# A change to a kernel

A Trainium2 kernel in raw Bass. Each change is traced through the code before it is run; then its result is given, and at the end why.

## The inputs

From the reference program:

~~~python
D_MODEL = 1024
BATCH = 1
SEQ = 256
DEPTH = 1
GRID_W = 64
CTX_LEN = 256
HG_HEADS = 4
HG_DK = 128
HG_DV = 128
GLA_HEADS = 4
GLA_DK = 64
GLA_DV = 128
GLA_GATE_RANK = 16
GLA_GATE_NORM = 16.0
HG_KW = HG_HEADS * HG_DK
HG_VW = HG_HEADS * HG_DV
GLA_KW = GLA_HEADS * GLA_DK
GLA_VW = GLA_HEADS * GLA_DV
D_MIX = HG_VW + GLA_VW
CHUNK = 64
PEER_HEADS = 8
PEER_NKEYS = 128
PEER_EXPERTS = PEER_NKEYS * PEER_NKEYS
PEER_DQ = 256
PEER_TOPK = 16
PEER_BLOCK = 128
ALPHA = (2.0 * DEPTH) ** 0.25
BETA = (8.0 * DEPTH) ** -0.25
EPS = 1e-6
LB_FLOOR = 1e-30
IN_SPLITS = (HG_KW, HG_KW, HG_KW, HG_VW, HG_VW, GLA_KW, GLA_KW, GLA_VW, GLA_VW, GLA_GATE_RANK, GLA_GATE_RANK)
D_IN = sum(IN_SPLITS)
IN_SPLIT_POINTS = [int(p) for p in np.cumsum(IN_SPLITS)[:-1]]
DEPTH_2 = 2
Q_BLOCK = 128
D_MIX_2 = D_MODEL
LRU_WIDTH = D_MIX_2 // 2
LRU_BLOCKS = 8
LRU_BLOCK_W = LRU_WIDTH // LRU_BLOCKS
CONV_W = 4
RG_C = 8.0
ATTN_WIDTH = D_MIX_2 - LRU_WIDTH
DIFF_HEADS = 4
DIFF_DH = DIFF_VDIM // 2
def setup_inputs(seed=0):
    out = dict(first_inputs(seed))
    for name, value in second_inputs(seed + 1).items():
        if name != "x":
            out[name + "_2"] = value
    return out
def setup_inputs(seed=0):
    import zlib
    import numpy as np
    out = dict(_drawn_inputs(seed))
    spreads = {}
    factors = {'ctx': 3.005,
     'c_ctx': 3.117,
     'b_ada': 3.127,
     'b_gk': 8.0,
     'hg_norm': 8.0,
     'gla_norm': 8.0,
     'ln1_g_2': 3.965,
     'ln2_g_2': 2.983,
     'gate_a_b_2': 8.0,
     'gate_x_b_2': 8.0,
     'lam_q1_2': 8.0,
     'lam_k1_2': 4.793,
     'lam_k2_2': 3.232,
     'subln_g_2': 8.0,
     'final_g_2': 2.889}
    for name, (base, spread) in spreads.items():
        noise = np.random.default_rng([zlib.crc32(name.encode()), seed]).standard_normal(out[name].shape)
        drawn = base * np.exp(spread * noise) if base else spread * noise
        out[name] = __import__('jax').numpy.asarray(drawn.astype(out[name].dtype))
    for name, factor in factors.items():
        out[name] = (out[name] * factor).astype(out[name].dtype)
    return out
~~~

## The kernel

This version passes the check below. Parts that the changes do not touch are left out, as marked.

~~~python
import math
from contextlib import ExitStack
import numpy as np
import concourse.bass as bass
from concourse import mybir
F32 = mybir.dt.float32
F32R = mybir.dt.float32r
I32 = mybir.dt.int32
U32 = mybir.dt.uint32
ALU = mybir.AluOpType
ACT = mybir.ActivationFunctionType
AX = mybir.AxisListType
P = 128
D = 1024
C = D // P
N = 256
NC = 256
L = N + NC
U = 4
# ... lines 20 to 39 left out
EXPERTS = 8
MORE = 3
WIDE = 2048
ROUNDS = EXPERTS + MORE
# ... lines 44 to 53 left out
    at, out = 0, {}
# ... lines 55 to 61 left out
    def __init__(self, sem):
        self.sem = sem
        self.base = 0
    def at(self, k):
        return self.base + k
    def passed(self, k):
        self.base += k
class Steps:
    def __init__(self, eng, count, start=0):
        self.eng, self.count, self.k, self.start = eng, count, 0, start
# ... lines 72 to 75 left out
class Core:
    def __init__(self, nc, ctx):
        self.nc, self.ctx = nc, ctx
        self.counts = {}
        self.spare = []
        self.norms = 0
        self.bank = [ctx.enter_context(nc.psum_tensor(f"bank{i}", [P, 512], F32)) for i in range(8)]
        self.slot = [ctx.enter_context(nc.sbuf_tensor(f"slot{u}", [P, C, P], F32)) for u in range(U)]
        self.landed = [self.count(f"tile_landed_{u}") for u in range(U)]
        self.tiles_used = self.count("tiles_used")
        self.bank_free = self.count("bank_free")
        self.pair_free = self.count("pair_free")
    def sb(self, ctx, name, shape, dt=F32):
        return ctx.enter_context(self.nc.sbuf_tensor(name, shape, dt))
# ... lines 90 to 97 left out
        for count, k in reached:
# ... lines 99 to 108 left out
    used, free = core.tiles_used, core.bank_free
# ... lines 110 to 112 left out
        def _(sp):
            if rounds > 1:
                with sp.Fori(1, rounds) as i:
                    for u in range(U):
                        sp.wait_ge(used.sem, used.at(1 - U) + i * U + u)
                        core.load_tile(sp, u, tiles(i * U + u))
            for u in range(U):
                sp.wait_ge(used.sem, used.at(T - U + u + 1))
                if next_tiles is not None:
                    core.load_tile(sp, u, next_tiles(u))
        @block.tensor
        def _(pe):
            with pe.Fori(0, rounds) as i:
                for u in range(U):
                    pe.wait_ge(core.landed[u].sem, core.landed[u].at(16) + i * 16)
                    pe.wait_ge(free.sem, free.at(u + 1) + i * U)
                    products(pe, i * U + u, u).then_inc(used.sem, 1)
        @block.vector
        def _(dve):
            with dve.Fori(0, rounds) as i:
                for u in range(U):
                    dve.wait_ge(used.sem, used.at(u + 1) + i * U)
                    evacuate(dve, i * U + u, u).then_inc(free.sem, 1)
# ... lines 136 to 139 left out
class Split:
    def __init__(self, core, ctx, name, source, n):
        self.source = source
        self.high, self.low = (core.sb(ctx, f"{name}_{part}", [P, C, n], F32R) for part in ("high", "low"))
        self.made = False
class Halver:
    def __init__(self, core, ctx, name):
        self.core = core
        self.tile_hi, self.tile_lo = (core.sb(ctx, f"{name}_tile_{part}", [P, 2, C, P], F32R) for part in ("high", "low"))
        self.hi_ready, self.lo_ready, self.hi_used, self.moving_split, self.low_split = (
            core.count(n) for n in ("tile_high_ready", "tile_low_ready", "tile_high_used", "moving_high", "moving_low"))
    def credit(self, act):
        act.sem_inc(self.hi_used.sem, 2)
        act.sem_inc(self.lo_ready.sem, 2)
    def high(self, act, place, i):
        core, u = self.core, place % U
# ... lines 156 to 160 left out
        core, slot = self.core, self.core.slot[place % U]
# ... lines 162 to 167 left out
        core, nc, skip = self.core, self.core.nc, not (opens and closes)
# ... lines 169 to 181 left out
    def split_high(self, act, split):
        for c in range(C):
            self.core.nc.scalar.activation(split.high[:, c, :], split.source[:, c, :], ACT.Copy).then_inc(self.moving_split.sem, 1)
    def split_low(self, dve, split):
        for c in range(C):
            dve.wait_ge(self.moving_split.sem, self.moving_split.at(c + 1))
            self.core.nc.vector.tensor_tensor(split.low[:, c, :], split.source[:, c, :], split.high[:, c, :].bitcast(F32), ALU.subtract)\
                .then_inc(self.low_split.sem, 1)
    def passed(self, tiles, split_moving):
        self.hi_ready.passed(tiles)
        self.hi_used.passed(tiles + 2)
        self.lo_ready.passed(tiles + 2)
        self.moving_split.passed(C if split_moving else 0)
        self.low_split.passed(C if split_moving else 0)
def project_split(core, halver, tiles, T, split, lo, n, evacuate, next_tiles):
    used, free = core.tiles_used, core.bank_free
    rounds = T // U
    fresh = not split.made
    split.made = True
# ... lines 201 to 203 left out
        def _(sp):
            if rounds > 1:
                with sp.Fori(1, rounds) as i:
                    for u in range(U):
                        halver.reload(sp, u, i, tiles(i * U + u))
            if next_tiles is not None:
                for u in range(U):
                    halver.reload(sp, T + u, 0, next_tiles(u))
        @block.scalar
        def _(act):
            halver.credit(act)
            if fresh:
                halver.split_high(act, split)
            with act.Fori(0, rounds) as i:
                for u in range(U):
                    halver.high(act, u, i)
        @block.tensor
        def _(pe):
            if fresh:
                pe.wait_ge(halver.low_split.sem, halver.low_split.at(C))
            with pe.Fori(0, rounds) as i:
                for u in range(U):
                    pe.wait_ge(free.sem, free.at(u + 1) + i * U)
                    halver.products(pe, u, i, lambda c: core.bank[u][:, 0:n], cut(split.high), cut(split.low), True, True)
# ... lines 228 to 259 left out
    mean_ready, centred, squared = core.count("mean_ready"), core.count("centred"), core.count("squared")
    var_ready, std_ready = core.count("var_ready"), core.count("std_ready")
    scaled, shifted, own = core.count("scaled"), core.count("shifted"), core.count("norm_vector_steps")
# ... lines 263 to 267 left out
        def _(pe):
            if centre:
                for c in range(C):
                    last = nc.tensor.matmul(mean[:, 0:n], core.avg[:], x[:, c, 0:n], start=(c == 0), stop=(c == C - 1))
                last.then_inc(mean_ready.sem, 1)
            for c in range(C):
                pe.wait_ge(squared.sem, squared.at(c + 1))
                last = nc.tensor.matmul(var[:, 0:n], core.avg[:], sq[:, c, 0:n], start=(c == 0), stop=(c == C - 1))
            last.then_inc(var_ready.sem, 1)
# ... lines 277 to 315 left out
    shifted.passed(sum(C for g in groups if g[3] is not None))
def kernel_program(nc, a):
    with ExitStack() as ctx:
        core = Core(nc, ctx)
        vec = core.sb(ctx, "vec", [P, NVEC])
        const = core.sb(ctx, "const", [P, 4, P])
        core.avg = core.sb(ctx, "avg", [P, P])
        core.avg_head = core.sb(ctx, "avg_head", [P, P])
        core.zeros = core.sb(ctx, "zeros", [P, P])
        core.vcols = lambda name: vec[:, COLS[name][0]:COLS[name][0] + COLS[name][1]]
        core.col = lambda name, j: vec[:, COLS[name][0] + j:COLS[name][0] + j + 1]
        core.ident = const[:, 0, :]
        core.rot = const[:, 1, :]
        core.iota = const[:, 2, :]
        core.before = const[:, 3, :]
        core.x1 = core.sb(ctx, "x1", [P, C, N])
        core.mod = core.sb(ctx, "mod", [P, 48, 2])
        core.mod2 = core.sb(ctx, "mod2", [P, DEPTH_2 * 48, 1])
        core.c2s = core.sb(ctx, "c2s", [P, C, 1])
        core.gain = core.sb(ctx, "gain", [P, DEPTH_2, 2, C])
        core.rate = core.sb(ctx, "lru_rate", [P, DEPTH_2, 2, 4])
        first_mixer(core, a, vec, const)
        retrieval(core, a)
        core.h = core.sb(ctx, "h", [P, C, N])
# ... lines 340 to 348 left out
def front(core, ctx, a, vec, const):
# ... lines 350 to 353 left out
    high, low, tile_hi, tile_lo = 0, 16, 32, 40
    Z, LA, ZT, K, Q, H, LAT, MASK, ACC, SMALL = 48, 72, 96, 114, 138, 144, 160, 168, 172, 176
    V = tile_hi
    def at(name, kb, shape, dt=F32):
        return nc.alloc_sbuf_tensor_at(name, shape, dt, offset=arena + int(kb * KB))
# ... lines 359 to 402 left out
    T = len(TILES)
    HALVED = 12
# ... lines 405 to 411 left out
    S = core.count
# ... lines 413 to 419 left out
    silued, mean_ready, centred, squared, var_ready, std_ready, rooted, normal, column, modded = (S(n) for n in (
        "vector_silu", "mean_ready", "centred", "squared", "var_ready", "std_ready", "opening_root", "normalised", "mod_columns_made", "mod_added"))
    turned = S("h_by_columns_made")
    h_made, h_high, h_low = S("h_made"), S("moving_high"), S("moving_low")
    hi_ready, lo_ready, hi_used, used, emptied = (S(n) for n in (
# ... lines 425 to 458 left out
    with nc.Block() as block:
# ... lines 460 to 512 left out
        def _(act):
            def tile_high(n):
                u = n % SLOTS
                act.wait_ge(core.landed[u].sem, 16 * (n // SLOTS + 1))
                if n >= 2:
                    act.wait_ge(hi_used.sem, n - 1)
                    act.wait_ge(lo_ready.sem, n - 1)
                nc.scalar.activation(w_hi[:, n % 2], core.slot[u][:], ACT.Copy).then_inc(hi_ready.sem, 1)
# ... lines 521 to 918 left out
        def _(pe):
# ... lines 920 to 954 left out
            def first_pair():
# ... lines 956 to 1132 left out
class CentredParts:
    def __init__(self, core, ctx_sb, name, x, out, gain, shift, banks):
        self.core, self.x, self.out, self.gain, self.shift = core, x, out, gain, shift
        self.mean, self.var = (b[:, 0:N] for b in banks)
        self.xc, self.sq = ctx_sb(f"{name}_centred", [P, C, N]), ctx_sb(f"{name}_squares", [P, C, N])
        self.std, self.rstd = (ctx_sb(f"{name}_{part}", [P, N]) for part in ("std", "rstd"))
        self.mean_ready, self.centred, self.squared, self.var_ready, self.std_ready, self.inverted, self.scaled, self.shifted = (
            core.count(f"{name}_{part}") for part in ("mean_ready", "centre_done", "square_done", "var_done", "std_done", "inverse_done", "scale_done", "shift_done"))
    def tensor_mean(self, pe, c):
        ins = self.core.nc.tensor.matmul(self.mean, self.core.avg[:], self.x[:, c, :], start=(c == 0), stop=(c == C - 1))
# ... lines 1143 to 1171 left out
    def passed(self):
        for count, k in ((self.mean_ready, 1), (self.centred, C), (self.squared, C), (self.var_ready, 1), (self.std_ready, 1), (self.inverted, 1),
                         (self.scaled, C), (self.shifted, C)):
            count.passed(k)
def mixer_to_query(core, a, mix, h, within, halver, split, qt):
# ... lines 1177 to 1187 left out
    loaded, late_loaded, doubled, used, added = core.count("residual_loaded"), core.count("late_out_loaded"), core.count("residual_scaled"), core.tiles_used, core.count("residual_gated")
    tile = [core.slot[t] for t in range(U)] + late
    free, T = core.bank_free, 16
    rounds = T // U
    split.made = True
# ... lines 1193 to 1196 left out
    with nc.Block() as block:
        @block.sync
        def _(sp):
            sp.dma_start(xl[:], a["x"][:, :, NC:L]).then_inc(loaded.sem, 16)
            for t in range(U, C):
                sp.dma_start(tile[t][:].rearrange("p c m -> p (c m)"), a["w_out"][t]).then_inc(late_loaded.sem, 16)
            for u in range(U):
                sp.wait_ge(used.sem, out_used(u + 1))
                core.load_tile(sp, u, a["w_query"][u])
            with sp.Fori(1, rounds) as i:
                for u in range(U):
                    halver.reload(sp, u, i, a["w_query"][i * U + u])
            for u in range(U):
                halver.reload(sp, T + u, 0, a["peer_u"][u])
        @block.tensor
        def _(pe):
# ... lines 1213 to 1215 left out
            def project_two():
# ... lines 1217 to 1220 left out
                for c in range(C):
                    pe.wait_ge(halver.low_split.sem, halver.low_split.at(c + 1))
                    for u in range(2):
# ... lines 1224 to 1226 left out
                        low = nc.tensor.matmul(out, halver.tile_lo[:, u, c, :], split.high[:, c, :], start=False, stop=(c == C - 1))
# ... lines 1228 to 1283 left out
        def _(dve):
# ... lines 1285 to 1287 left out
            def low(c):
                dve.wait_ge(two.shifted.sem, two.shifted.at(c + 1))
                nc.vector.tensor_tensor(split.low[:, c, :], h[:, c, :], split.high[:, c, :].bitcast(F32), ALU.subtract).then_inc(halver.low_split.sem, 1)
# ... lines 1291 to 1326 left out
    for count, k in ((loaded, 16), (late_loaded, 16 * (C - U)), (doubled, C), (used, T), (free, T), (added, C)):
# ... lines 1328 to 1337 left out
EARLY_IN_SPREAD = 12
EARLY = EARLY_IN_CHOICE + EARLY_IN_SPREAD
STAGES = 3
def retrieval(core, a):
    nc = core.nc
    early = nc.dram_tensor("early_activations", [P, EARLY * N], F32, kind="Internal").ap()
    with ExitStack() as ctx:
        sb = lambda name, shape, dt=F32: core.sb(ctx, name, shape, dt)
        with ExitStack() as cg:
            side = core.sb(cg, "picked_or_ada", [P, D])
            picked = side[:, 0:3 * N].rearrange("p (j n) -> p j n", j=3)
            split = Split(core, cg, "h", None, N)
# ... lines 1350 to 1369 left out
def choose(core, a, h, qt, picked, stage, early, within):
# ... lines 1371 to 1373 left out
    at, names = 0, {}
    sets = []
    for tt in range(2):
        at = next(places)
# ... lines 1378 to 1387 left out
        core.count(x) for x in ("keys_loaded", "keys_scored", "choose_vector_steps", "choice_exp", "choice_ready",
                                "choice_turned", "choice_kept", "scores_kept"))
    used, geled = core.tiles_used, core.count("early_gelu")
# ... lines 1391 to 1394 left out
    with nc.Block() as block:
# ... lines 1396 to 1443 left out
        def _(dve):
            steps = Steps(dve, own)
            def pick(tt, s, s_rest, v, vi, vif, cand, cand_rest, top, pos, rc, rcf, last_row, abf, hit, out, tot):
# ... lines 1447 to 1475 left out
                row, place = rcf[:, 0, :], rcf[:, 1, :]
# ... lines 1477 to 1520 left out
    for count, k in ((scored, 8), (own, n_own.pop()), (scores_kept, 8), (expd, 2), (ready, 4), (turned, 2), (kept, 2), (used, TE), (geled, TE)):
# ... lines 1522 to 1527 left out
def spread_weights(core, ctx, a, h, picked, picked_room, weights, stage, early):
# ... lines 1529 to 1532 left out
    R = EARLY_IN_SPREAD // STAGES
# ... lines 1534 to 1539 left out
    used, geled = core.tiles_used, core.count("early_gelu")
# ... lines 1541 to 1562 left out
        def _(dve):
            dve.sem_inc(made.sem, W)
            nc.vector.tensor_scalar(minus, picked[:, 2, :], -1.0, None, ALU.mult).then_inc(negated.sem, 1)
            with dve.Fori(0, R) as i:
                for k in range(G):
                    w, t0 = k % W, i * (G * B) + k * B
                    dve.wait_ge(made.sem, made.at(k + 1) + i * G)
                    nc.vector.tensor_tensor(one_a[:, w], iota_b, first_keys(t0), ALU.is_equal).then_inc(marked.sem, 1)
                    for j in range(B - 1):
                        nc.vector.tensor_scalar(one_b[:, w, j, :], core.iota, picked[:, 1, bass.ds(t0 + j, 1)],
                                                picked[:, 2, bass.ds(t0 + j, 1)], ALU.is_equal, ALU.mult).then_inc(marked.sem, 1)
# ... lines 1574 to 1642 left out
def experts(core, ctx, a, weights, split, side, early):
# ... lines 1644 to 1650 left out
    used = core.tiles_used
    geled, weighed, weigh_steps, act_high = (core.count(n) for n in ("expert_gelu", "expert_weighed", "weigh_steps", "act_high_made"))
    halver = Halver(core, ctx, "expert")
# ... lines 1654 to 1656 left out
    S = DEPTH_2 * 6
# ... lines 1658 to 1667 left out
    with nc.Block() as block:
# ... lines 1669 to 1835 left out
        def _(dve):
            lower = lambda place, i: halver.lower(dve, place, i)
            def weigh(w, n, source, tile, i=0):
                dve.wait_ge(act_high.sem, act_high.at(n - 1) + i) if not isinstance(n, int) or n >= 2 else None
                dve.wait_ge(weighed.sem, weighed.at(n - 1) + i) if not isinstance(n, int) or n >= 2 else None
                row = weights[:, :, bass.ds(tile, 1)].rearrange("p t o -> p (t o)")
# ... lines 1842 to 1856 left out
            def add_tile(t, g=0):
# ... lines 1858 to 1862 left out
                row, by = slots[t % 2][:], core.c2s[:, c, :]
# ... lines 1864 to 1929 left out
def second_block(core, a):
    nc = core.nc
    with ExitStack() as ctx:
        sb = lambda name, shape, dt=F32: core.sb(ctx, name, shape, dt)
        cos = sb("cos", [P, N])
        sin = sb("sin", [P, N])
        hide = sb("hide", [P, 2, N])
        lam = sb("lam", [P, DEPTH_2, 1])
        x = core.x1
        router = sb("router_w", [P, C, EXPERTS])
# ... lines 1940 to 1958 stand in the diff
    def tensor(self, pe):
        for c in range(C):
            pe.wait_ge(self.squared.sem, self.squared.at(c + 1))
            last = self.core.nc.tensor.matmul(self.var, self.core.avg[:], self.sq[:, c, :], start=(c == 0), stop=(c == C - 1))
        last.then_inc(self.var_ready.sem, 1)
    def vector(self, dve):
        nc = self.core.nc
        dve.wait_ge(self.std_ready.sem, self.std_ready.at(1))
        nc.vector.reciprocal(self.rstd[:], self.std[:]).then_inc(self.inverted.sem, 1)
        dve.wait_ge(self.inverted.sem, self.inverted.at(1))
# ... lines 1969 to 1974 stand in the diff
                ready(c)
            self.core.nc.scalar.activation(self.sq[:, c, :], self.x[:, c, :], ACT.Square).then_inc(self.squared.sem, 1)
    def scalar(self, act):
        nc = self.core.nc
        act.wait_ge(self.var_ready.sem, self.var_ready.at(1))
# ... lines 1980 to 1989 stand in the diff
        self.added = core.count("ffn_added")
    def tensor(self, pe):
        pass
    def vector(self, dve):
        dve.wait_ge(self.core.tiles_used.sem, self.products)
# ... lines 1995 to 1997 left out
    def scalar(self, act):
        self.first.squares(act, lambda c: act.wait_ge(self.added.sem, self.added.at(c + 1)))
    def passed(self):
        self.added.passed(C)
class FromExperts:
    def __init__(self, core, x, first, room):
        self.core, self.x, self.first = core, x, first
        self.by_token = room[:, 0:2 * D // N, :].rearrange("p (t k) n -> p t (k n)", t=2)
        self.kept_0, self.kept_1, self.turned, self.joined, self.mean_ready, self.centred, self.squared, self.var_ready = (core.count(n) for n in (
            "retrieved_kept_0", "retrieved_kept_1", "retrieved_turned", "retrieved_joined", "retrieved_mean", "retrieved_centred",
            "retrieved_squared", "retrieved_variance"))
        self.rooted, self.inverted, self.scaled, self.moved, self.gained, self.rated, self.rate_steps = (core.count(n) for n in (
            "retrieved_root", "retrieved_inverse", "retrieved_scaled", "retrieved_moved", "gains_ready", "lru_rate_scalar", "lru_rate_steps"))
        self.gamma, self.beta = core.vcols("ln_gamma1"), core.vcols("ln_beta1")
# ... lines 2012 to 2070 left out
    def scalar(self, act):
        core, nc, x = self.core, self.core.nc, self.x
        for half in range(2):
            out, bank = self.part(0, half)
            nc.scalar.activation(out, bank, ACT.Copy).then_inc(self.kept_0.sem, 1)
# ... lines 2076 to 2080 left out
        nc.scalar.activation(core.rate[:, :, 1, :], core.rate[:, :, 1, :], ACT.Ln, bias=core.col("one", 0)).then_inc(self.rated.sem, 1)
        for c in range(C):
            act.wait_ge(self.centred.sem, self.centred.at(c + 1))
            nc.scalar.activation(self.first.sq[:, c, :], x[:, c, :], ACT.Square).then_inc(self.squared.sem, 1)
        act.wait_ge(self.var_ready.sem, self.var_ready.at(1))
        nc.scalar.activation(self.first.std[:], self.first.var, ACT.Sqrt, bias=core.col("eps", 0)).then_inc(self.rooted.sem, 1)
        for c in range(C):
            act.wait_ge(self.scaled.sem, self.scaled.at(c + 1))
            nc.scalar.activation(self.first.sq[:, c, :], x[:, c, :], ACT.Square, bias=self.beta[:, c:c + 1]).then_inc(self.first.squared.sem, 1)
    def passed(self):
        for count, k in ((self.kept_0, 2), (self.kept_1, 2), (self.turned, 4), (self.joined, C), (self.mean_ready, 1), (self.centred, C), (self.squared, C),
                         (self.var_ready, 1), (self.rooted, 1), (self.inverted, 1), (self.scaled, C), (self.moved, C), (self.gained, 4), (self.rated, 3),
# ... lines 2093 to 2104 stand in the diff
        a, sem = self.a, self.loaded.sem
        sp.dma_start(self.row[:], a["pos"].rearrange("(o n) -> o n", o=1).broadcast_to([P, N])).then_inc(sem, 16)
        sp.dma_start(self.col[:], a["pos_cols"]).then_inc(sem, 16)
        sp.dma_start(self.lv[:], a["lam_rows"].broadcast_to([P, DEPTH_2, 4, DH])).then_inc(sem, 16)
    def vector(self, dve):
        nc, ang, turns = self.core.nc, self.ang, self.turns
# ... lines 2111 to 2140 left out
    def scalar(self, act):
        nc = self.core.nc
        act.wait_ge(self.angle.sem, self.angle.at(1))
        nc.scalar.activation(self.sin[:], self.ang[:], ACT.Sin).then_inc(self.done.sem, 1)
        nc.scalar.activation(self.turns[:], self.ang[:], ACT.Abs).then_inc(self.done.sem, 1)
        act.wait_ge(self.done.sem, self.done.at(2))
        nc.scalar.activation(self.cos[:], self.turns[:], ACT.Sin, scale=-1.0, bias=self.core.col("halfpi", 0)).then_inc(self.done.sem, 1)
        act.wait_ge(self.angle.sem, self.angle.at(2))
        nc.scalar.activation(self.ls[:], self.ls[:], ACT.Exp).then_inc(self.done.sem, 1)
# ... lines 2150 to 2156 stand in the diff
    z = sb("z", [P, 12, N])
# ... lines 2158 to 2169 left out
    junk = sb("att_junk", [P, P])
# ... lines 2171 to 2182 stand in the diff
         "lru_loaded", "out_tiles_loaded", "layer_emptied", "conv_steps", "lru_products", "lru_gates", "lru_scaled",
# ... lines 2184 to 2191 left out
    with nc.Block() as block:
        @block.sync
        def _(sp):
            if pos is not None:
                pos.sync(sp)
            sp.dma_start(wg[:], a["lru_gates"][l]).then_inc(gates_loaded.sem, 16)
# ... lines 2198 to 2204 stand in the diff
            if next_tiles is not None:
                for u in range(U):
                    sp.wait_ge(used.sem, used.at(T - U + u + 1))
# ... lines 2208 to 2229 stand in the diff
                for w in range(2):
# ... lines 2231 to 2233 left out
            def rot(g):
                pe.wait_ge(emptied.sem, emptied.at(2 * g + 6))
# ... lines 2236 to 2283 left out
                        last.then_inc(out_made.sem, 1)
# ... lines 2285 to 2291 stand in the diff
            rot(0)
# ... lines 2293 to 2326 left out
            if router is not None:
                pe.wait_ge(router_loaded.sem, router_loaded.at(16))
                for c in range(C):
                    pe.wait_ge(second.shifted.sem, second.shifted.at(c + 1))
                    last = nc.tensor.matmul(core.bank[3][0:EXPERTS, 0:N], router[:, c, :], h[:, c, :], start=(c == 0), stop=(c == C - 1))
# ... lines 2332 to 2338 stand in the diff
                    ins = nc.scalar.activation(z[:, w, :], bank[:, 0:N], ACT.Copy)
                elif w < 8:
                    ins = nc.scalar.activation(gy[:, w - 4, :], bank[:, 0:N], ACT.Gelu_apprx_tanh)
                elif w < 16:
                    ins = nc.scalar.activation(z[:, w - 4, :], bank[:, 0:N], ACT.Copy)
                else:
                    ins = nc.scalar.activation(v[:, :, (w - 16) * P:(w - 16) * P + P], bank[:, 0:N].rearrange("p (t n) -> p t n", t=2), ACT.Copy)
                ins.then_inc(emptied.sem, 1)
            def exps(g):
                for c in range(2):
                    act.wait_ge(shifted.sem, shifted.at(2 * g + c + 1))
# ... lines 2350 to 2355 stand in the diff
                empty(n)
            for w, (out, bias) in enumerate(((r, f"gate_a_b{l}"), (i_, f"gate_x_b{l}"))):
                for t in range(T4):
                    act.wait_ge(gate_made.sem, gate_made.at(4 * w + t // 2 * 2 + 2))
                    nc.scalar.activation(out[:, t, :], core.bank[4 + 2 * w + t // 2][:, (t % 2) * N:(t % 2) * N + N], ACT.Sigmoid,
                                         bias=core.col(bias, t)).then_inc(gated.sem, 1)
# ... lines 2362 to 2386 left out
            for g in range(H):
                act.wait_ge(flipped.sem, flipped.at(g + 1))
                nc.scalar.activation(pt[:, g], core.bank[g][:, :].rearrange("p (k n) -> p k n", n=N), ACT.Copy).then_inc(flip_kept.sem, 1)
# ... lines 2390 to 2396 left out
            act.wait_ge(o_squared.sem, o_squared.at(8))
# ... lines 2398 to 2403 stand in the diff
            both = lambda t: t[:].rearrange("p (o n) -> p o n", o=1).broadcast_to([P, 2, N])
            def convolve(t):
                dve.wait_ge(emptied.sem, emptied.at(t + 1))
                nc.vector.tensor_scalar(conv[:, t, :], z[:, t, :], core.col(f"conv_w{l}", 12 + t), core.col(f"conv_b{l}", t), ALU.mult, ALU.add)\
# ... lines 2408 to 2412 left out
            def rope(g):
                dve.wait_ge(emptied.sem, emptied.at(2 * g + 6))
# ... lines 2415 to 2493 left out
            for g in range(2):
                dve.wait_ge(o_turned.sem, o_turned.at(g + 1))
                nc.vector.tensor_scalar(mix[:, 4 + 2 * g:6 + 2 * g, :], core.bank[2 + g][:, :].rearrange("p (k n) -> p k n", n=N),
                                        core.col(f"subln_g{l}", 0), 1.0 - lambda_init(l), ALU.mult, ALU.mult).then_inc(heads_mixed.sem, 1)
# ... lines 2498 to 2501 left out
            second.vector(dve)
    for count, k in ((gates_loaded, 16), (out_loaded, 16 * C), (emptied, T), (conved, 16), (gate_made, 8), (gated, 8), (lru_scaled, 4),
                     (lru_exp, 1), (lru_tanh, 1), (lru_sq, 1), (lru_ready, 1), (lru_root, 1), (lru_in, 2), (scanned, 4), (lru_mixed, 1), (half_turned, 4),
                     (half_used, 4), (roped, 4), (scored, 8), (softened, 16), (shifted, 8), (expd, 16), (finished, 16), (mixed, 8), (flipped, 4),
# ... lines 2506 to 2511 stand in the diff
        core.landed[u].passed(16 * (T // U))
# ... lines 2513 to 2524 stand in the diff
    silued, ready, own = core.count("ffn_silu"), core.count("ffn_hidden"), core.count("ffn_vector_steps")
    R1, R2 = 2 * FT // U, FT // U
    R = R1 + R2
    with nc.Block() as block:
        @block.sync
        def _(sp):
            with sp.Fori(1, R1) as i:
                for u in range(U):
                    halver.reload(sp, u, i, gu[u % 2, i * 2 + u // 2])
            with sp.Fori(0, R2) as i:
                for u in range(U):
                    halver.reload(sp, U * R1 + u, i, down[i * U + u])
            for u in range(U):
                halver.reload(sp, U * R + u, 0, next_tiles(u))
# ... lines 2539 to 2545 stand in the diff
                        pe.wait_ge(free.sem, free.at(u // 2 + 1) + i * 2)
                    halver.products(pe, u, i, lambda c: core.bank[u][:, 0:N], lambda c: split.high[:, c, :], lambda c: split.low[:, c, :],
# ... lines 2548 to 2555 left out
        def _(act):
# ... lines 2557 to 2559 left out
            def round_(place, i, before, here):
                for u in range(U):
                    halver.high(act, place + u, i)
                    if u == 1 and before is not None:
                        silu(1, before)
# ... lines 2565 to 2571 stand in the diff
            round_(U * R1, 0, R1 - 1, False)
            with act.Fori(1, R2) as i:
                round_(U * R1, i, None, False)
        @block.vector
        def _(dve):
            def hidden(w, i):
# ... lines 2578 to 2580 left out
                nc.vector.tensor_tensor(whole[:, w, :], sg[:, w, :], core.bank[2 * w + 1][:, 0:N], ALU.mult).then_inc(own.sem, 1)
# ... lines 2582 to 2584 left out
                nc.vector.tensor_tensor(lo, whole[:, w, :], hi.bitcast(F32), ALU.subtract).then_inc(ready.sem, 1)
            def round_(place, i, before, here):
                for u in range(U):
                    halver.lower(dve, place + u, i)
                    if u == 1 and before is not None:
# ... lines 2590 to 2596 stand in the diff
            round_(U * R1, 0, R1 - 1, False)
            with dve.Fori(1, R2) as i:
                round_(U * R1, i, None, False)
    used.passed(U * R)
    free.passed(FT)
# ... lines 2602 to 2608 stand in the diff
    nc = core.nc
    sb = lambda name, shape, dt=F32: core.sb(ctx, name, shape, dt)
    shares, place_cols, first = sb("shares", [P, 2, EXPERTS]), sb("place_cols", [P, 2, EXPERTS]), sb("first", [P, ROUNDS + 1])
    table, ht = sb("round_table", [1, ROUNDS + 2], I32), sb("h_tokens", [P, 2, D])
# ... lines 2613 to 2619 left out
    sq, std, rstd = sb("end_squares", [P, C, N]), sb("end_std", [P, N]), sb("end_rstd", [P, N])
# ... lines 2621 to 2628 left out
    gu, down = a["moe_gu"], a["moe_d"]
# ... lines 2630 to 2648 left out
    hi_ready, lo_ready, used = core.count("wide_high_ready"), core.count("wide_low_ready"), core.count("wide_used")
# ... lines 2650 to 2663 left out
    with nc.Block() as block:
# ... lines 2665 to 2683 left out
        def _(pe):
            by_tile = lambda b: core.bank[b][:, :].rearrange("p (t m) -> p t m", t=4)
            def products(k, n, out, high, low, opens, closes):
# ... lines 2687 to 3099 left out
~~~

## The check

Each version is built for the chip and then run in the instruction-level simulator with its race detector on. The run must end, and the outputs must be finite and agree with the reference within bounds. A version can fail by a data race, a semaphore race, a deadlock, NaN or inf, wrong values, a read of memory that it has not written, or a refusal by the build. The simulator fills memory that was never written with NaN and refuses most reads of bytes that still belong to an earlier tile. The race detector takes semaphore waits and drains, with what follows from them, as order. Queue order serves between TensorE's matmuls and transposes, except in the row-tile case below; on another engine it does not order a compute instruction's write after an earlier compute instruction's read, whatever the distance. It also counts as data races, when nothing orders them, two engines on one PSUM bank and 32-partition quadrant, reads included; two matmuls from different row tiles of one tiling mode into one bank and quadrant; and two Pool instructions in which different Q7 cores both read or both write the same 16 partitions, the cores being counted from each operand's start partition. A wait on an engine's compute instruction covers its earlier compute instructions. Most reads of SBUF or PSUM bytes last written under another tensor's name are refused, padding included.

## Change 1, to the kernel above

~~~diff
--- before.py
+++ after.py
@@ -1940,19 +1940,23 @@
         for l in range(DEPTH_2):
             m = lambda s, l=l: core.mod2[:, 48 * l + 8 * s:48 * l + 8 * s + 8, 0]
             moe = l % 2 == 1
-            with ExitStack() as c1:
-                mix_layer(core, c1, a, l, x, m, cos, sin, hide, lam, None if moe else lambda u: a["ffn_gu"][u % 2, u // 2], router if moe else None)
-            with ExitStack() as c1:
-                if moe:
+            with ExitStack() as c2:
+                split = Split(core, c2, f"layer_{l}", core.h, N)
+                with ExitStack() as c1:
+                    mix_layer(core, c1, a, l, x, m, cos, sin, hide, lam, None if moe else lambda u: a["ffn_gu"][u % 2, u // 2], router if moe else None, split)
+                if not moe:
+                    with ExitStack() as c1:
+                        feed_forward(core, c1, a["ffn_gu"], a["ffn_d"], lambda u: a["w_in_2"][20 + u], split)
+            if moe:
+                with ExitStack() as c1:
                     routed_feed_forward(core, c1, a, x, m(5))
-                else:
-                    feed_forward(core, c1, a["ffn_gu"], a["ffn_d"], lambda u: a["w_in_2"][20 + u])
 def lambda_init(l):
     return 0.8 - 0.6 * float(np.exp(-0.3 * l))
 class NormParts:
-    def __init__(self, core, ctx, name, x, out, gain, shift, bank):
+    def __init__(self, core, ctx, name, x, out, gain, shift, bank, room, halver, split, whole):
         self.core, self.x, self.out, self.gain, self.shift, self.var = core, x, out, gain, shift, bank[:, 0:N]
-        self.sq = core.sb(ctx, f"{name}_squares", [P, C, N])
+        self.halver, self.split, self.whole = halver, split, whole
+        self.sq = room[:, 0:C, :]
         self.std, self.rstd = (core.sb(ctx, f"{name}_{part}", [P, N]) for part in ("std", "rstd"))
         self.squared, self.var_ready, self.std_ready, self.inverted, self.scaled, self.shifted = (core.count(f"{kind}_{part}") for kind in (name.rsplit("_", 1)[0],) for part in (
             "squared", "var_ready", "std_ready", "inverted", "scaled", "shifted"))
@@ -1969,6 +1973,22 @@
         for c in range(C):
             nc.vector.scalar_tensor_tensor(self.out[:, c, :], self.x[:, c, :], self.gain[:, c:c + 1], self.rstd[:], ALU.mult, ALU.mult)\
                 .then_inc(self.scaled.sem, 1)
+            if self.split is not None and c >= 2:
+                self.low(dve, c - 2)
+        if self.split is not None:
+            self.low(dve, C - 2)
+            self.low(dve, C - 1)
+    def low(self, dve, c):
+        nc, split, halver = self.core.nc, self.split, self.halver
+        if self.whole:
+            dve.wait_ge(self.shifted.sem, self.shifted.at(c + 1))
+            ins = nc.vector.tensor_tensor(split.low[:, c, :], self.out[:, c, :], split.high[:, c, :].bitcast(F32), ALU.subtract)
+        else:
+            dve.wait_ge(self.scaled.sem, self.scaled.at(c + 1))
+            dve.wait_ge(halver.moving_split.sem, halver.moving_split.at(c + 1))
+            ins = nc.vector.scalar_tensor_tensor(split.low[:, c, :], self.out[:, c, :], self.shift[:, c:c + 1], split.high[:, c, :].bitcast(F32),
+                                                 ALU.add, ALU.subtract)
+        ins.then_inc(halver.low_split.sem, 1)
     def squares(self, act, ready=None):
         for c in range(C):
             if ready is not None:
@@ -1980,10 +2000,18 @@
         nc.scalar.activation(self.std[:], self.var, ACT.Sqrt, bias=self.core.col("eps", 0)).then_inc(self.std_ready.sem, 1)
         for c in range(C):
             act.wait_ge(self.scaled.sem, self.scaled.at(c + 1))
-            nc.scalar.activation(self.out[:, c, :], self.out[:, c, :], ACT.Identity, bias=self.shift[:, c:c + 1]).then_inc(self.shifted.sem, 1)
+            if self.split is not None:
+                nc.scalar.activation(self.split.high[:, c, :], self.out[:, c, :], ACT.Identity, bias=self.shift[:, c:c + 1])\
+                    .then_inc(self.halver.moving_split.sem, 1)
+            if self.whole:
+                nc.scalar.activation(self.out[:, c, :], self.out[:, c, :], ACT.Identity, bias=self.shift[:, c:c + 1]).then_inc(self.shifted.sem, 1)
     def passed(self):
-        for count, k in ((self.squared, C), (self.var_ready, 1), (self.std_ready, 1), (self.inverted, 1), (self.scaled, C), (self.shifted, C)):
+        for count, k in ((self.squared, C), (self.var_ready, 1), (self.std_ready, 1), (self.inverted, 1), (self.scaled, C),
+                         (self.shifted, C if self.whole else 0)):
             count.passed(k)
+        if self.split is not None:
+            self.halver.moving_split.passed(C)
+            self.halver.low_split.passed(C)
 class FromFeedForward:
     def __init__(self, core, x, first, gate, products):
         self.core, self.x, self.first, self.gate, self.products = core, x, first, gate, products
@@ -2093,12 +2121,12 @@
                          (self.rate_steps, 3)):
             count.passed(k)
 class Positions:
-    def __init__(self, core, ctx, a, cos, sin, hide, lam):
+    def __init__(self, core, ctx, a, cos, sin, hide, lam, room):
         self.core, self.a, self.cos, self.sin, self.hide, self.lam = core, a, cos, sin, hide, lam
         sb = lambda name, shape, dt=F32: core.sb(ctx, name, shape, dt)
-        self.row, self.col, self.rowc, self.colc = sb("pos_row", [P, N], I32), sb("pos_col", [P, 2], I32), sb("chunk_row", [P, N], I32), sb("chunk_col", [P, 2], I32)
-        self.rowf, self.rowcf, self.colcf = sb("pos_f", [P, N]), sb("chunk_row_f", [P, N]), sb("chunk_col_f", [P, 2])
-        self.turns, self.ang = sb("turns", [P, N]), sb("ang", [P, N])
+        self.row, self.rowc = (room[:, k, :].bitcast(I32) for k in range(2))
+        self.rowf, self.rowcf, self.turns, self.ang = (room[:, k, :] for k in range(2, 6))
+        self.col, self.colc, self.colcf = sb("pos_col", [P, 2], I32), sb("chunk_col", [P, 2], I32), sb("chunk_col_f", [P, 2])
         self.lv, self.lp, self.ls = sb("lv", [P, DEPTH_2, 4, DH]), sb("lp", [P, DEPTH_2 * 2, DH]), sb("ls", [P, DEPTH_2 * 2])
         self.loaded, self.own, self.angle, self.done = (core.count(n) for n in ("positions_loaded", "positions_vector_steps", "angles_ready", "sines_ready"))
     def sync(self, sp):
@@ -2150,7 +2178,7 @@
     def passed(self):
         for count, k in ((self.loaded, 48), (self.own, self.steps.k), (self.angle, 2), (self.done, 4)):
             count.passed(k)
-def mix_layer(core, ctx, a, l, x, mods, cos, sin, hide, lam, next_tiles, router):
+def mix_layer(core, ctx, a, l, x, mods, cos, sin, hide, lam, next_tiles, router, split):
     nc = core.nc
     H, T4 = 4, 4
     sb = lambda name, shape, dt=F32: core.sb(ctx, f"{name}_{l}", shape, dt)
@@ -2171,12 +2199,15 @@
     sums, roots = sb("att_sums", [P, H, 2]), sb("att_roots", [P, H, 2])
     normed = sb("att_normed", [P, H, 2, P])
     h = core.h
-    first = NormParts(core, ctx, f"before_{l}", x, h, core.gain[:, l, 0], mods(0), core.bank[5 if l == 0 else 0])
+    halver = Halver(core, ctx, f"layer_{l}")
+    first = NormParts(core, ctx, f"before_{l}", x, h, core.gain[:, l, 0], mods(0), core.bank[5 if l == 0 else 0], z, halver, split, True)
     opening = FromExperts(core, x, first, s) if l == 0 else FromFeedForward(core, x, first, core.mod2[:, 40:48, 0], core.tiles_used.at(0))
-    second = NormParts(core, ctx, f"after_{l}", x, h, core.gain[:, l, 1], mods(3), core.bank[0])
-    pos = Positions(core, ctx, a, cos, sin, hide, lam) if l == 0 else None
+    second = NormParts(core, ctx, f"after_{l}", x, h, core.gain[:, l, 1], mods(3), core.bank[0], z, halver, None if l == 1 else split, l == 1)
+    pos = Positions(core, ctx, a, cos, sin, hide, lam, s[:, 8:16, :]) if l == 0 else None
     ORDER = [0, 1, 2, 3, 8, 12, 9, 13, 10, 14, 11, 15, 16, 17, 18, 19, 4, 5, 6, 7]
     T = len(ORDER)
+    HALVED = [n for n in range(T) if ORDER[n] < 16]
+    K = len(HALVED)
     (gates_loaded, out_loaded, emptied, conved, gate_made, gated, lru_scaled, lru_exp, lru_tanh, lru_sq, lru_ready, lru_root,
      lru_in, scanned, lru_mixed, half_turned, half_used, roped, scored, softened, shifted, expd, finished, mixed, flipped, flip_kept, o_made, o_squared, o_rooted,
      o_recip, o_normed, o_turned, heads_mixed, out_made, out_added) = (core.count(n) for n in (
@@ -2198,7 +2229,10 @@
             if router is not None:
                 sp.dma_start(router[:], a["router"]).then_inc(router_loaded.sem, 16)
             for n in range(4, T):
-                sp.wait_ge(used.sem, used.at(n - 3))
+                if n - 4 in HALVED:
+                    sp.wait_ge(halver.lo_ready.sem, halver.lo_ready.at(HALVED.index(n - 4) + 3))
+                else:
+                    sp.wait_ge(used.sem, used.at(n - 3))
                 core.load_tile(sp, n % U, a["w_in_2"][ORDER[n] + 20 * l])
                 if n >= 8 and n < 16:
                     sp.dma_start(wo[n - 8][:].rearrange("p c m -> p (c m)"), a["w_out_2"][n - 8 + 8 * l]).then_inc(out_loaded.sem, 16)
@@ -2208,22 +2242,32 @@
                     core.load_tile(sp, u, next_tiles(u))
         @block.tensor
         def _(pe):
+            def first_pair():
+                for u in range(2):
+                    pe.wait_ge(halver.hi_ready.sem, halver.hi_ready.at(u + 1))
+                    pe.wait_ge(halver.lo_ready.sem, halver.lo_ready.at(u + 3))
+                for c in range(C):
+                    pe.wait_ge(halver.low_split.sem, halver.low_split.at(c + 1))
+                    for u in range(2):
+                        out = core.bank[u][:, 0:N]
+                        nc.tensor.matmul(out, halver.tile_hi[:, u, c, :], split.high[:, c, :], start=(c == 0), stop=False)
+                        high = nc.tensor.matmul(out, halver.tile_hi[:, u, c, :], split.low[:, c, :], start=False, stop=False)
+                        low = nc.tensor.matmul(out, halver.tile_lo[:, u, c, :], split.high[:, c, :], start=False, stop=(c == C - 1))
+                        if c == C - 1:
+                            high.then_inc(halver.hi_used.sem, 1)
+                            low.then_inc(used.sem, 1)
             def tile(n):
                 w, u, bank = ORDER[n], n % U, core.bank[n % 2]
-                pe.wait_ge(core.landed[u].sem, core.landed[u].at(16 * (n // U + 1)))
-                if n >= 2:
-                    pe.wait_ge(emptied.sem, emptied.at(n - 1))
+                pe.wait_ge(emptied.sem, emptied.at(n - 1))
                 if w < 16:
-                    for c in range(C):
-                        if n == 0:
-                            pe.wait_ge(first.shifted.sem, first.shifted.at(c + 1))
-                        last = nc.tensor.matmul(bank[:, 0:N], core.slot[u][:, c, :], h[:, c, :], start=(c == 0), stop=(c == C - 1))
+                    halver.products(pe, HALVED.index(n), 0, lambda c: bank[:, 0:N], lambda c: split.high[:, c, :], lambda c: split.low[:, c, :], True, True)
                 else:
+                    pe.wait_ge(core.landed[u].sem, core.landed[u].at(16 * (n // U + 1)))
                     for tt in range(2):
                         for c in range(C):
                             last = nc.tensor.matmul(bank[:, tt * P:tt * P + P], h[:, c, tt * P:tt * P + P], core.slot[u][:, c, :],
                                                     start=(c == 0), stop=(c == C - 1))
-                last.then_inc(used.sem, 1)
+                    last.then_inc(used.sem, 1)
             def gates():
                 pe.wait_ge(gates_loaded.sem, gates_loaded.at(16))
                 pe.wait_ge(conved.sem, conved.at(16))
@@ -2285,7 +2329,8 @@
             opening.tensor(pe)
             first.tensor(pe)
             idle_products(core, 7, 3)
-            for n in range(6):
+            first_pair()
+            for n in range(2, 6):
                 tile(n)
             gates()
             tile(6)
@@ -2332,7 +2377,16 @@
                 last.then_inc(logits_made.sem, 1)
         @block.scalar
         def _(act):
+            def tile_high(n):
+                if n not in HALVED:
+                    return
+                k, u = HALVED.index(n), n % U
+                act.wait_ge(core.landed[u].sem, core.landed[u].at(16 * (n // U + 1)))
+                act.wait_ge(halver.hi_used.sem, halver.hi_used.at(k + 1))
+                act.wait_ge(halver.lo_ready.sem, halver.lo_ready.at(k + 1))
+                nc.scalar.activation(halver.tile_hi[:, k % 2], core.slot[u][:], ACT.Copy).then_inc(halver.hi_ready.sem, 1)
             def empty(n):
+                tile_high(n + 2)
                 act.wait_ge(used.sem, used.at(n + 1))
                 w, bank = ORDER[n], core.bank[n % 2]
                 if w < 4:
@@ -2350,6 +2404,9 @@
                     for tt in range(2):
                         j = 4 * g + 2 * c + tt
                         nc.scalar.activation(s[:, j, :], s[:, j, :], ACT.Exp, bias=mx[:, j:j + 1], accum_out=tot[:, j:j + 1]).then_inc(expd.sem, 1)
+            halver.credit(act)
+            tile_high(0)
+            tile_high(1)
             opening.scalar(act)
             first.scalar(act)
             for n in range(6):
@@ -2398,6 +2455,16 @@
             nc.scalar.activation(sums[:], sums[:], ACT.Sqrt, scale=1.0 / P, bias=core.col("eps", 0)).then_inc(o_rooted.sem, 1)
             second.squares(act, lambda c: act.wait_ge(out_added.sem, out_added.at(c + 1)))
             second.scalar(act)
+        @block.gpsimd
+        def _(pool):
+            for k, n in enumerate(HALVED):
+                if k >= 2:
+                    pool.wait_ge(used.sem, used.at(HALVED[k - 2] + 1))
+                pool.wait_ge(halver.hi_ready.sem, halver.hi_ready.at(k + 1))
+                for c in range(0, C, 4):
+                    last = nc.gpsimd.tensor_tensor(halver.tile_lo[:, k % 2, c:c + 4, :], core.slot[n % U][:, c:c + 4, :],
+                                                   halver.tile_hi[:, k % 2, c:c + 4, :].bitcast(F32), ALU.subtract)
+                last.then_inc(halver.lo_ready.sem, 1)
         @block.vector
         def _(dve):
             flat = lambda t: t[:].rearrange("p t n -> p (t n)")
@@ -2506,6 +2573,7 @@
                      (flip_kept, 4), (o_made, 2), (o_squared, 8), (o_rooted, 1), (o_recip, 1), (o_normed, 2), (o_turned, 2), (heads_mixed, 2),
                      (out_made, 4), (out_added, 8), (used, T)):
         count.passed(k)
+    halver.passed(K, False)
     if router is not None:
         router_loaded.passed(16)
     for u in range(U):
@@ -2513,12 +2581,11 @@
     for part in (opening, first, second, pos):
         if part is not None:
             part.passed()
-def feed_forward(core, ctx, gu, down, next_tiles):
+def feed_forward(core, ctx, gu, down, next_tiles, split):
     nc = core.nc
     hid_hi = core.sb(ctx, "hid_high", [P, FT, N], F32R)
     hid_lo = core.sb(ctx, "hid_low", [P, FT, N], F32R)
     whole = core.sb(ctx, "hid_whole", [P, 2, N])
-    split = Split(core, ctx, "ffn", core.h, N)
     halver = Halver(core, ctx, "ffn")
     sg = core.sb(ctx, "silu", [P, 2, N])
     used, free = core.tiles_used, core.pair_free
@@ -2539,7 +2606,6 @@
         @block.tensor
         def _(pe):
             zero_banks(core, pe, range(4, 8))
-            pe.wait_ge(halver.low_split.sem, halver.low_split.at(C))
             with pe.Fori(0, R1) as i:
                 for u in range(U):
                     if u % 2 == 0:
@@ -2565,7 +2631,6 @@
                     if u == 3 and here:
                         silu(0, i)
             halver.credit(act)
-            halver.split_high(act, split)
             round_(0, 0, None, True)
             with act.Fori(1, R1) as i:
                 round_(0, i, i - 1, True)
@@ -2590,7 +2655,6 @@
                         hidden(1, before)
                     if u == 3 and here:
                         hidden(0, i)
-            halver.split_low(dve, split)
             round_(0, 0, None, True)
             with dve.Fori(1, R1) as i:
                 round_(0, i, i - 1, True)
@@ -2602,7 +2666,7 @@
     silued.passed(FT)
     ready.passed(FT)
     own.passed(FT)
-    halver.passed(U * R, True)
+    halver.passed(U * R, False)
     for u in range(U):
         core.landed[u].passed(16 * R)
 def routed_feed_forward(core, ctx, a, x, gate):
~~~

### Trace

1. The hunks, in order.
   - `second_block`: one `Split` per layer around `mix_layer`, and also around `feed_forward` when the layer is not moe.
   - `NormParts`: squares move into `room` (`z`). New `halver`, `split`, `whole`; new `low`. `scalar` writes `split.high` and, if whole, shifts `out` in place. `passed` advances `moving_split` and `low_split`.
   - `Positions`: six scratch rows become views of `s[:, 8:16, :]`.
   - `mix_layer`: a `Halver`, `HALVED`, `K`; the SP wait moves to `lo_ready`; PE gets `first_pair` and `halver.products`; ACT gets `tile_high`; a new Pool block makes `tile_lo`; `halver.passed(K, False)`.
   - `feed_forward`: takes the split; its `split_high`, `split_low` and the PE wait on `low_split` go.

2. Space. Each split costs 2 x 8 x 256 x 4 = 16384 bytes per partition. The halver costs 2 x 2 x 8 x 128 x 4 = 16384. Two square tiles of 8192 and about 6 KiB of position rows go. Growth in `mix_layer` is near 10 KiB. Most of the layer's allocations are left out, so no total can be formed.

3. `HALVED`. `ORDER[n] < 16` holds for n = 0..11 (0,1,2,3,8,12,9,13,10,14,11,15) and for n = 16..19 (4..7). So K = 16, with `HALVED.index(16)` = 12. Tiles n = 12..15 use plain products of whole `h`, which is why `first` keeps `whole=True`.

4. Can the tile ring deadlock? `credit` gives `hi_used` and `lo_ready` 2 each.
   - First trips: `tile_high(0)` waits for `hi_used` 1 and `lo_ready` 1, both met. `empty(0)` calls `tile_high(2)` (k=2), which waits for `hi_used` 3, given by `first_pair`'s `high.then_inc`, and for `lo_ready` 3, given by Pool's k=0. Neither depends on `empty(0)`.
   - Pool at k=2 waits for `used.at(1)`, from `first_pair`. SP at n=4 waits for `lo_ready` 3, from Pool's k=0.
   - Middle: `empty(14)` calls `tile_high(16)` (k=12), needing slot 0's fifth load. SP issues that after `used` 13, which PE's tile 12 gives before. It also needs `hi_used` 13, which is k=10's release.
   - Last: `empty(17)` calls `tile_high(19)`; `empty(18)` asks for n=20, which returns at `if n not in HALVED`.
   - The cycle is acyclic on the printed lines.

5. Pool operands. Slot, `tile_hi` and `tile_lo` are all SBUF, so the Trainium skill's rule that GpSimd cannot reach PSUM is kept. The two instructions per tile touch disjoint column halves over all 128 partitions, core by core alike. The `lo_ready` increment sits on the second; a wait on it covers the first. Overwriting `tile_lo[k % 2]` follows `used.at(HALVED[k - 2] + 1)`, the completion of its last reader. These accesses are ordered.

6. Does reusing `z` for squares collide? ACT first writes `z` in `empty`, after `first.scalar`, which waited for `var_ready`; PE's reads of the squares precede that increment. For `second`, the attention readers of `z` are long past on the printed dependencies, though some lines are left out. `s[:, 8:16]` is disjoint from `FromExperts`' `room[:, 0:8]` (2 x 1024 / 256 = 8). The later score writes into `s` stand in omitted lines and are not judged.

7. `NormParts.scalar` with split and whole, as `first` in layer 0. For c = 0 ACT waits `scaled.at(1)`, then issues
   `nc.scalar.activation(self.split.high[:, c, :], self.out[:, c, :], ACT.Identity, ...)`, incrementing `moving_split`, and at once
   `nc.scalar.activation(self.out[:, c, :], self.out[:, c, :], ...)`.
   Is the second's write of `h[:, 0, :]` ordered after the first's read of those bytes? Nothing stands between them: no wait on `moving_split`, no drain. They are two ACT instructions, and the check says that outside TensorE queue order does not order a write after an earlier read. The same 256 columns are involved, for all eight c. This is an unordered read and write, on every schedule, in layer 0 already.

8. `low` for `first`: DVE waits `shifted.at(c + 1)`, whose increment is on the later ACT instruction. A wait on an engine's compute instruction covers its earlier compute instructions, so `split.high[c]` is covered too. The wait orders DVE, but it does nothing for the two ACT instructions between themselves.

9. `low` for `second` in layer 0 (`whole=False`). It waits for
   `halver.moving_split.sem, halver.moving_split.at(c + 1)`. `first` and `second` share one halver, and both run in one block. `at` returns `base + k`, and `base` moves only in `passed`, called after the block. So both norms ask for base+1..base+8. `first` has already raised the count by 8, so all of `second`'s waits are met on arrival.
   - What remains for c = 0 is `scaled.at(1)`. ACT waits for the same value before writing `split.high[:, 0, :]` for `second`. DVE's `low(0)` comes after its scaling of c = 2, while ACT's write may still be running: a read on DVE and a write on ACT with no order between them.
   - If stale highs are read, `low` would be (out + shift) minus `first`'s high, and the feed-forward values would go wrong as well.

10. The semaphores' own rule in step 9: the increments all come from ACT's queue in sequence. The fault is a threshold too low, not competing increments. PE's `low_split.at(c + 1)` in `first_pair` is met by `first`'s DVE steps, which come first in the queue; `second`'s come after the attention work.

11. `feed_forward`'s removed wait on `low_split`: the split is finished inside the preceding block. What orders two blocks is not printed as a line, but the old code relied on that boundary for `h`. No separate fault is needed here. `h` left unshifted in layer 0 has no visible whole reader afterwards, since `router` is None there.

12. Weighing. The ring, the Pool operands and the scratch views hold on printed lines. Two unordered pairs do not. The earliest is ACT's read of `h[:, c, :]` for `split.high` against ACT's in-place write right after it, in `first.scalar` of layer 0, present on every schedule. The second is DVE's read of `split.high` in `second.low` behind a threshold that `first` already met. Both are data races, and the race detector should stop at the first before any value comparison.

Verdict before the run: it fails with a data race (chance of passing: 4 in 100).

### Result

The version failed with a data race.

~~~text
RaceCondition: Single-core race (core 0)
READ(layer_0_high) without proper synchronization with prior op WRITE(layer_0_high) which is Activation instruction #1085, but this READ is only synchronized with Activation instructions through #1084.
Prior Instruction I-11769 : ACT Activation wait:S[gate_clamped]>=9 out=[dt.float32r@layer_0_high_set:[[2048, 128], [1, 256]]] in=[dt.float32@h_set:[[2048, 128], [1, 256]], dt.float32@mod2_set+24:[[96, 128], [1, 1]], 1, 0] func=ActivationFunctionType.Identity  update:S[moving_high]++1
Current Instruction I-12184 : DVE TensorScalarPtr wait:S[moving_high]>=25 out=[dt.float32r@layer_0_low_set:[[2048, 128], [1, 256]]] in=[dt.float32@h_set:[[2048, 128], [1, 256]], dt.float32@mod2_set+24:[[96, 128], [1, 1]], dt.float32@layer_0_high_set:[[2048, 128], [1, 256]]] op0=AluOpType.add reverse0=False op1=AluOpType.subtract reverse1=False apply_transpose=False is_tensor_scalar_addr=False is_scalar_tensor_tensor=True is_tensor_tensor_scan=False negate_second_output=False  update:S[moving_low]++1
~~~

## Trying a fix

Step 9 found this fault. I-12184 is `second.low(0)`, whose `moving_high` wait of 25 is base 24 plus 1, already met by `first`; I-11769, Activation #1085, is the unwaited `split.high` write. The repair must count `first`'s C increments, giving 33 to 40.

~~~diff
--- before.py
+++ after.py
@@ -1986,5 +1986,5 @@
         else:
             dve.wait_ge(self.scaled.sem, self.scaled.at(c + 1))
-            dve.wait_ge(halver.moving_split.sem, halver.moving_split.at(c + 1))
+            dve.wait_ge(halver.moving_split.sem, halver.moving_split.at(C + c + 1))
             ins = nc.vector.scalar_tensor_tensor(split.low[:, c, :], self.out[:, c, :], self.shift[:, c:c + 1], split.high[:, c, :].bitcast(F32),
                                                  ALU.add, ALU.subtract)
~~~

Only layer 0's `second` takes the `else` branch, always after `first` raised the count by C, so column c now waits for its own write. ACT needs only `scaled.at(c + 1)`, which DVE gives earlier, so no cycle arises; `passed` already advances both shares. The pair of step 7 did not stop this run although it comes earlier. The risk is a later fault in `feed_forward` or layer 1, which the run had not reached. Chance of passing: 82 in 100.

The patched version passed the check.

The pass bears out the threshold: with C added, each `second.low` waits for its own column's high. The patch cures the fault and gives up no part of the change; it was not run on a chip. "ACT needs only" is too narrow: `scalar` also waits once for `var_ready`, which needs nothing from `low`, so no cycle follows. The fixed `C` suits only a norm that follows one split in its block; the printed code shows no other such place to mend.

## Why change 1 failed

The decider is in the code: `at` returns `self.base + k`, and `base` moves only in `passed`, after the block. `scaled.at(c + 1)` releases ACT to begin its write and says nothing of its end.

Before the change `feed_forward` made its own split, with one series of `C` increments in that block, so `split_low`'s `at(c + 1)` named the right write.

A chip could be harmed: the Trainium skill's architecture page says engines run in parallel, and unsynchronised access to the same memory is a real hazard.

The trace in hindsight. The verdict of a data race was right, but step 12 ranked a wrong cause first; step 9 holds the real one.

Step 7, "an unordered read and write, on every schedule", is not what the detector reported. The patched version keeps both ACT lines and passes, though the check's stated rule would seem to object; no printed wait explains this. Whether a chip minds that pair was not run.

Step 9, "both norms ask for base+1..base+8", is wrong for `moving_split`: only `second` waits on it, since `first` has `whole` True and waits on `shifted`.

Step 12, "the race detector should stop at the first", is false: it stopped at `second`'s read. Its "Both are data races" is borne out under this check only for the second pair.

Step 2's "near 10 KiB" is layer 0; layer 1, without `Positions`, grows 16 KiB.

The pass agrees with step 4 that the ring does not deadlock. Step 6 leaned on left-out attention lines.

To carry over. When two stages in one block come to share a counting semaphore whose base moves only after the block, add the first stage's increments to the second stage's thresholds, or give the second stage a count of its own; otherwise its waits can be met before its own increments.
